# Transformer block: FFNs, gated mixing, cross-attention and a three-branch gated mixer

A Trainium2 kernel in Tile, and a series of changes to it. Each change is traced through the code, then its result is given.

Weights stream through `wr` tiles, and `split` turns each chunk into a high and a low part. `mm3` then forms a product from three TensorE matmuls. Side work is written as Python generators: `spawn` runs one to its first `yield`, and each `tick` steps every active generator once, so the tick counts fix where its instructions stand in the code. PSUM has eight 2 KiB banks per partition (the Trainium skill, "PSUM — Partial Sum Buffer"), and `pa` and `pb` take four each. The scheduler derives waits from the order of reads and writes in the code, and a tile takes a slot of its tag at its first write, in code order.

## The inputs

The reference program's inputs, by name, type and shape:

~~~text
x: float32 [1, 512, 1024]
mem: float32 [1, 256, 1024]
ffn1_w_gate: float32 [1, 1024, 2816]
ffn1_w_up: float32 [1, 1024, 2816]
ffn1_w_down: float32 [1, 2816, 1024]
ln1_g: float32 [1, 1024]
ln1_b: float32 [1, 1024]
w_in: float32 [1, 1024, 3072]
hg_lb_logits: float32 [2, 4, 128]
hg_norm_g: float32 [1, 128]
sg_ln_g: float32 [1, 4, 128]
sg_ln_b: float32 [1, 4, 128]
sg_w_s: float32 [1, 4, 128, 128]
sg_b_s: float32 [1, 4, 128]
w_out: float32 [1, 1024, 1024]
ln2_g: float32 [1, 1024]
ln2_b: float32 [1, 1024]
mem_ln_g: float32 [1, 1024]
mem_ln_b: float32 [1, 1024]
xa_w_q: float32 [1, 1024, 1024]
xa_w_k: float32 [1, 1024, 1024]
xa_w_v: float32 [1, 1024, 1024]
xa_w_o: float32 [1, 1024, 1024]
ln3_g: float32 [1, 1024]
ln3_b: float32 [1, 1024]
ffn2_w_gate: float32 [1, 1024, 2816]
ffn2_w_up: float32 [1, 1024, 2816]
ffn2_w_down: float32 [1, 2816, 1024]
ln4_g: float32 [1, 1024]
ln4_b: float32 [1, 1024]
c_2: float32 [1, 1024]
ctx_2: float32 [1, 256, 1024]
c_ctx_2: float32 [1024]
norm_g_2: float32 [1, 1024]
w_ada_2: float32 [1, 1024, 3072]
b_ada_2: float32 [1, 3072]
w_in_2: float32 [1, 1024, 8704]
q_norm_g_2: float32 [1, 64]
k_norm_g_2: float32 [1, 64]
rpb_2: float32 [1, 8, 15, 31]
conv_short_w_2: float32 [1, 3, 512]
conv_conf_w_2: float32 [1, 31, 512]
conv_conf_b_2: float32 [1, 512]
ln_conf_g_2: float32 [1, 512]
ln_conf_b_2: float32 [1, 512]
w_out_a_2: float32 [1, 512, 1024]
w_out_b_2: float32 [1, 512, 1024]
w_out_c_2: float32 [1, 512, 1024]
w_o_2: float32 [1, 1024, 1024]
~~~

## The kernel

This version passes the check below. Parts that the changes do not touch are left out, as marked.

~~~python
from contextlib import ExitStack
import numpy as np
import concourse.bass as bass
import concourse.tile as tile
from concourse import mybir
F32 = mybir.dt.float32
F32R = mybir.dt.float32r
I32 = mybir.dt.int32
U8 = mybir.dt.uint8
AF = mybir.ActivationFunctionType
ALU = mybir.AluOpType
AX = mybir.AxisListType
PSUM = bass.MemoryType.PSUM
P = 128
T = 512
NT = 4
D = 1024
KD = 8
FF = 2816
KF = 22
ALPHA = 2.0 ** 0.25
LN_EPS = 1e-5
EPS2 = 1e-6
NEG = -1e30
COLS = [
# ... lines 26 to 29 left out
COL = {}
# ... lines 31 to 34 left out
NCOL = _o
def weight_order():
    o = [("wgu1", f, i) for f in range(1, KF) for i in range(2)]
    half = lambda name, nk: [(name, n, c) for n in range(2) for c in range(nk // 2)]
    four = lambda name: [(name, c) for c in range(4)]
    o += half("wd1", KF) + four("w_v")
    o += [("w_in_f", m) for m in (4, 5, 6, 7, 0, 1, 2, 3)] + four("w_iv") + [("w_in_f", m) for m in range(8, 16)]
    o += [("xa_k", m) for m in range(KD)] + half("w_out", KD)
    o += [("xa_v", n, c) for n in range(2) for c in range(4)] + [("xa_q", m) for m in range(KD)] + half("xa_o", KD)
    o += [("wgu2", f, i) for f in range(KF) for i in range(2)] + half("wd2", KF)
    o += four("w2_v") + four("w2_k")
    o += [("w2_glu", m) for m in range(8)] + [("w2_b", m) for m in range(16)]
    def gates(b):
        r = []
        for j in range(KD):
            r.append(("w2_gate" + b, j))
            if j % 2 == 0:
                r.append(("w2_out" + b, j // 2))
        return r
    o += gates("b") + [("w2_cz", m) for m in range(4)] + four("w2_q")
    o += [("w2_az", m) for m in range(4)] + gates("c")
    o += [("w2_gatea", 0)]
    for j in range(KD):
        o += [("w2_gatea", j + 1)] if j + 1 < KD else []
        o += [("w2_outa", j // 2)] if j % 2 == 0 else []
    return o + half("w_o", KD)
def program(tc, io, tap=None, stage=99):
    nc = tc.nc
    V, S, G, TE, SY = nc.vector, nc.scalar, nc.gpsimd, nc.tensor, nc.sync
    with ExitStack() as es:
        pool = lambda name, bufs, **kw: es.enter_context(tc.tile_pool(name=name, bufs=bufs, **kw))
        cst = pool("cst", 1)
        wr = pool("wr", 4)
        ws = pool("ws", 4)
        a8 = pool("a8", 18)
        tp = pool("tp", 5)
        sm = pool("sm", 4)
        s1 = pool("s1", 16)
        pa = pool("pa", 4, space=PSUM)
        pb = pool("pb", 4, space=PSUM)
        cnt = [0]
        def nm(s):
            cnt[0] += 1
            return f"{s}{cnt[0]}"
        def slot(dt=F32, shape=(P, 4, T)):
            return a8.tile(list(shape), dt, tag="a8", name=nm("a"))
        def tmp(w=T, dt=F32):
            return tp.tile([P, w], dt, tag="t", name=nm("t"))
        def small(w, tag="s"):
            return (s1 if w == 1 else sm).tile([P, w], F32, tag=f"{tag}{w}", name=nm("s"))
        def bankA():
            return pa.tile([P, T], F32, tag="A", name=nm("pA"))
        def bankB():
            return pb.tile([P, T], F32, tag="B", name=nm("pB"))
        f32 = lambda ap: ap.bitcast(F32)
        blk = lambda ap, i: ap[:, i * P:(i + 1) * P]
        quad = lambda ap: ap.rearrange("p (j t) -> p j t", j=4)
        active = []
        def spawn(gen):
            if next(gen, active) is not active:
                active.append(gen)
        def tick():
            for g in list(active):
                if next(g, active) is active:
                    active.remove(g)
        def wait(n):
            for _ in range(n):
                yield
        def drain():
            while active:
                tick()
        def split(src, hi, lo):
            S.copy(out=hi, in_=src)
            V.tensor_sub(out=lo, in0=src, in1=f32(hi))
        def chunk(src, spare=False):
            raw = wr.tile([P, 1024], F32, tag="wr", name=nm("wr"))
            SY.dma_start(out=raw, in_=src)
            if spare:
                both = slot(F32R, (P, 2, 1024))
                hi, lo = both[:, 0], both[:, 1]
            else:
                hi = ws.tile([P, 1024], F32R, tag="wh", name=nm("wh"))
                lo = ws.tile([P, 1024], F32R, tag="wl", name=nm("wl"))
            split(raw, hi, lo)
            return hi, lo
        order = weight_order()
        ready = []
        used = [0]
        AHEAD = 1
        def use(name, *idx):
            i = used[0]
            assert order[i] == (name, *idx), (order[i], name, idx)
            used[0] += 1
            load(i + 1 + AHEAD)
            w = ready[i]
            ready[i] = None
            return w
        def load(upto, spare=False):
            while len(ready) < min(len(order), upto):
                n, *ix = order[len(ready)]
                ready.append(chunk(io[n][tuple(ix)], spare))
        def mm3(ps, lh, ll, rh, rl, first, last):
            TE.matmul(ps, lh, rh, start=first, stop=False)
            TE.matmul(ps, lh, rl, start=False, stop=False)
            TE.matmul(ps, ll, rh, start=False, stop=last)
        class Pair:
            def __init__(self, n, w=T):
                self.n = n
                self.per = 4 * T // w
                m = -(-n // self.per)
                self.h = [slot(F32R, (P, self.per, w)) for _ in range(m)]
                self.l = [slot(F32R, (P, self.per, w)) for _ in range(m)]
            def hi(self, k):
                return self.h[k // self.per][:, k % self.per]
            def lo(self, k):
                return self.l[k // self.per][:, k % self.per]
        class Order:
            def __init__(self, x, order):
                self.x, self.order = x, order
            def hi(self, k):
                return self.x.hi(self.order[k])
            def lo(self, k):
                return self.x.lo(self.order[k])
        def feat(ps, w, x, n=KD, w0=0):
            h, l = w
            for k in range(n):
                c = slice(w0 + k * P, w0 + (k + 1) * P)
                mm3(ps, h[:, c], l[:, c], x.hi(k), x.lo(k), k == 0, k == n - 1)
                if k % 4 == 3:
                    tick()
        def feat_halves(pss, wcs, normed):
            for i in range(2):
                c = slice(i * T // 2, (i + 1) * T // 2)
                x = normed.need(2 * i, 2 * i + 1)
                for ps, (h, l) in zip(pss, wcs):
                    for k in range(KD):
                        mm3(ps[:, c], blk(h, k), blk(l, k), x.hi(k)[:, c], x.lo(k)[:, c], k == 0, k == KD - 1)
                        if k % 4 == 3:
                            tick()
        def tok(ps, w, j, x, k, t, first, last):
            h, l = w
            c = slice(j * T, (j + 1) * T)
            s = slice(t * P, (t + 1) * P)
            mm3(ps, x.hi(k)[:, s], x.lo(k)[:, s], h[:, c], l[:, c], first, last)
        def tok_proj(name, idx, *parts, every=4):
            wcs = [use(name, *idx, c) for c in range(4)]
            for x, evac, nt in parts:
                for t in range(nt):
                    xt = x.need(t) if isinstance(x, Normed) else x
                    ps = bankA()
                    for k in range(KD):
                        tok(ps, wcs[k // 2], k % 2, xt, k, t, k == 0, k == KD - 1)
                        if k == KD - 1:
                            evac(t, ps)
                        if (k + 1) % every == 0:
                            tick()
        def keep(dst):
            return lambda t, ps: S.copy(out=dst[:, t], in_=ps)
        def rstd(var, eps, n=1, scale=1.0):
            w, y, t = small(n), small(n), small(n)
            V.tensor_scalar(out=w, in0=var, scalar1=float(0.5 * scale), scalar2=float(0.5 * eps), op0=ALU.mult, op1=ALU.add)
# ... lines 196 to 204 left out
            return y
        def rstd_start(var, eps, scale=1.0):
            w, r, y = small(1), small(1), small(1)
            V.tensor_scalar(out=w, in0=var, scalar1=float(-0.5 * scale), scalar2=float(-0.5 * eps), op0=ALU.mult, op1=ALU.add)
            V.reciprocal(out=r, in_=w)
            S.activation(out=y, in_=r, func=AF.Sqrt, scale=-0.5)
            return w, y
        def rstd_end(w, y):
            t, z = small(1), small(1)
            V.scalar_tensor_tensor(out=t, in0=y, scalar=w, in1=y, op0=ALU.mult, op1=ALU.mult)
            V.scalar_tensor_tensor(out=z, in0=t, scalar=1.5, in1=y, op0=ALU.add, op1=ALU.mult)
            return z
        def mean_var(parts):
            st = sm.tile([P, len(parts), 6], F32, tag=f"st{len(parts)}", name=nm("st"))
            for i, p in enumerate(parts):
                V.bn_stats(out=st[:, i], in_=p)
            mv = small(2, "mv")
            V.bn_aggr(out=mv, in_=st)
            return mv
        col = cst.tile([P, NCOL], F32, name="col")
        cc = lambda n, i=0, w=1: col[:, COL[n][0] + i:COL[n][0] + i + w]
        ident = cst.tile([P, P], F32, name="ident")
        masks = cst.tile([P, 6, P], U8, name="masks")
        ones = cst.tile([P, P], F32, name="ones")
        neg = cst.tile([P, 3, 32], F32, name="neg")
        lbt = cst.tile([P, 5, 4], F32, name="lbt")
        cs = cst.tile([P, 16], F32, name="cs")
        adaT = cst.tile([P, 24, 2], F32, name="adaT")
        modA = cst.tile([P, 2, KD], F32, name="modA")
        cwh = cst.tile([P, COL["cw"][1]], F32, name="cwh")
        def rows(*names):
            r = slot(F32, (P, 2, D))
            for i, n in enumerate(names):
                G.dma_start(out=r[:, i], in_=io[n].partition_broadcast(P))
            return r
        r01, r23 = slot(F32, (P, 2, D)), slot(F32, (P, 2, D))
        R = [r01[:, 0], r01[:, 1], r23[:, 0], r23[:, 1]]
        stats = {}
        def half_stats(t, n, r):
            if n == 0:
                stats[t] = sm.tile([P, 2, 6], F32, tag="stR", name=nm("st"))
            V.bn_stats(out=stats[t][:, n], in_=r)
        def to_feat(xs, x, t, scale, bias, bank=bankA):
            s = slice(t * P, (t + 1) * P)
            for half in range(2):
                ps = bank()
                for j in range(4):
                    TE.transpose(blk(ps, j), blk(xs, half * 4 + j), ident)
                hs = x.h[half] if x.per == 4 else x.h[0][:, half * 4:half * 4 + 4]
                ls = x.l[half] if x.per == 4 else x.l[0][:, half * 4:half * 4 + 4]
                raw = tmp()
                for j in range(4):
                    k = half * 4 + j
                    S.activation(out=blk(raw, j), in_=blk(ps, j), func=AF.Identity, scale=scale(k), bias=bias(k))
                S.copy(out=hs[:, :, s], in_=quad(raw))
                yield
                V.tensor_sub(out=ls[:, :, s], in0=quad(raw), in1=f32(hs[:, :, s]))
        class Normed:
            def __init__(self):
                self.x, self.done = None, set()
            def pair(self):
                if self.x is None:
                    self.x = Pair(KD)
                return self.x
            def need(self, *ts):
                while not self.done.issuperset(ts):
                    tick()
                return self.x
        def residual_norm(name, eps, late):
            gb = rows(name + "_g", name + "_b")
            out = Normed()
            g, b = (lambda k: cc(name + "_g", k)), (lambda k: cc(name + "_b", k))
            def finish(t):
                mv = small(2, "mv")
                V.bn_aggr(out=mv, in_=stats[t])
                w, y = rstd_start(mv[:, 1:2], eps)
                yield
                V.tensor_scalar(out=R[t], in0=R[t], scalar1=mv[:, 0:1], scalar2=rstd_end(w, y), op0=ALU.subtract, op1=ALU.mult)
                yield from wait(late)
                yield from to_feat(R[t], out.pair(), t, g, b)
                out.done.add(t)
            def affine():
                for t in range(NT):
                    tc.keep_in_program_order(V.tensor_mul(out=R[t], in0=R[t], in1=gb[:, 0]))
                    yield
                    tc.keep_in_program_order(V.tensor_add(out=R[t], in0=R[t], in1=gb[:, 1]))
                    yield
            out.affine = affine
            return out, finish
        def add_to(scale):
            def evac(t, n, ps):
                r = R[t][:, n * T:(n + 1) * T]
                V.scalar_tensor_tensor(out=r, in0=ps, scalar=scale, in1=r, op0=ALU.mult, op1=ALU.add)
                half_stats(t, n, r)
            return evac
        def down(name, x, nk, evac, finish=None, between=None):
            nch = nk // 2
            last = 3
            for n in range(2):
                bank = bankA if n == 0 else bankB
                pss = [bank() for _ in range(NT)]
                outer = nch if n == 0 else nch - last
                for c in range(outer):
                    wc = use(name, n, c)
                    for t in range(NT):
                        for j in range(2):
                            k = 2 * c + j
                            tok(pss[t], wc, j, x, k, t, k == 0, k == nk - 1)
                        if t % 2:
                            tick()
                if n == 0:
                    for t in range(NT):
                        evac(t, n, pss[t])
                    if between:
                        between()
                else:
                    wcs = [use(name, n, c) for c in range(outer, nch)]
                    if finish:
                        load(used[0] + 4, True)
                    for t in range(NT):
                        for i, wc in enumerate(wcs):
                            for j in range(2):
                                k = 2 * (outer + i) + j
                                tok(pss[t], wc, j, x, k, t, k == 0, k == nk - 1)
                            tick()
                        evac(t, n, pss[t])
                        if finish:
                            spawn(finish(t))
        def ffn(i, x, norm, first, inject=None, between=None):
            gs = [(slot(F32R), slot(F32R)) for _ in range(5)]
            gx = slot(F32R)
            class GP:
                def hi(self, k):
                    return gs[k // 4][0][:, k % 4] if k < 20 else gx[:, k - 20]
                def lo(self, k):
                    return gs[k // 4][1][:, k % 4] if k < 20 else gx[:, k - 18]
            g = GP()
            def act(f, pg, pu):
                s = tmp()
                S.activation(out=s, in_=pg, func=AF.Silu)
                V.tensor_mul(out=s, in0=s, in1=pu)
                split(s, g.hi(f), g.lo(f))
            for f in range(first(x, act), KF):
                x = x.x if isinstance(x, Normed) else x
                pg, pu = bankA(), bankA()
                feat(pg, use("wgu" + i, f, 0), x)
                feat(pu, use("wgu" + i, f, 1), x)
                act(f, pg, pu)
                if inject:
                    inject(f)
            normed, finish = norm()
            down("wd" + i, g, KF, add_to(0.5 / ALPHA), finish, between)
            return normed
        def load_start(x, act):
            xr = [slot(F32), slot(F32)]
            wt = [[], []]
            for half in range(2):
                for i in range(2):
                    raw = wr.tile([P, T], F32, tag="wr", name=nm("w0"))
                    SY.dma_start(out=raw, in_=io["wgu1"][0, i, :, half * T:(half + 1) * T])
                    if half == 0:
                        wt[i] = [ws.tile([P, 1024], F32R, tag=g, name=nm(g)) for g in ("wh", "wl")]
# ... lines 367 to 378 left out
        def halves_start(x, act):
            pss = [bankA() for _ in range(4)]
            feat_halves(pss, [use("wgu2", f, i) for f in range(2) for i in range(2)], x)
            for f in range(2):
                act(f, pss[2 * f], pss[2 * f + 1])
            spawn(x.affine())
            return 2
        oml, lb = lbt[:, 3], lbt[:, 4]
        def load_rest(f):
            if f == 4:
                for n, dst in (("cols", col), ("ident", ident), ("neg", neg)):
# ... lines 390 to 409 left out
        def conditioning(n, half):
            w = slot()
            SY.dma_start(out=w.rearrange("p (c j) n -> p c (j n)", c=2), in_=io["w_ada"][n, 2 * half:2 * half + 2].rearrange("c p f -> p c f"))
            for b in range(2):
                if half == 0:
                    acc[b] = tmp()
                for j in range(4):
                    k = 4 * half + j
                    s = cs[:, 8 * b + k:8 * b + k + 1]
                    if k == 0:
                        V.tensor_scalar(out=acc[b], in0=w[:, j], scalar1=s, scalar2=None, op0=ALU.mult)
                    else:
                        V.scalar_tensor_tensor(out=acc[b], in0=w[:, j], scalar=s, in1=acc[b], op0=ALU.mult, op1=ALU.add)
            if half == 1:
                spawn(columns(n, acc[0], acc[1]))
        def columns(n, *accs):
            for _ in range(8):
                yield
            ps = bankB()
            for b in range(2):
                for i in range(4):
                    TE.matmul(ps[:, 4 * b + i:4 * b + i + 1], blk(accs[b], i), ones[:, 0:1], start=True, stop=True)
            for b in range(2):
                V.tensor_add(out=adaT[:, 4 * n:4 * n + 4, b], in0=ps[:, 4 * b:4 * b + 4], in1=cc("ba", 4 * n, 4))
            if n == 5:
                for b in range(2):
                    V.scalar_tensor_tensor(out=modA[:, b], in0=adaT[:, 8:16, b], scalar=1.0, in1=cc("ng", 0, 8), op0=ALU.add, op1=ALU.mult)
        def dump():
            drain()
            for t in range(NT):
                SY.dma_start(out=io["out"][t * P:(t + 1) * P], in_=R[t])
        EPS1 = LN_EPS / ALPHA ** 2
        x1 = ffn("1", Pair(KD), lambda: residual_norm("ln1", EPS1, 5), load_start, load_rest)
        if stage == 1:
            x1.need(0, 1, 2, 3)
            spawn(x1.affine())
            return dump()
        sgw = slot()
        for i, n in enumerate(("sg_ln_g", "sg_ln_b", "sg_b_s")):
            G.dma_start(out=sgw[:, i], in_=io[n].partition_broadcast(P))
        wst = quad(sgw[:, 3])
        G.dma_start(out=wst, in_=io["sg_wT"])
        tri = tmp(P)
        G.dma_start(out=tri, in_=io["tri"])
        V.tensor_mul(out=wst, in0=wst, in1=tri[:, None, :].to_broadcast([P, 4, P]))
        mraw = slot(F32, (P, 6, P))
        G.dma_start(out=mraw, in_=io["masks"])
        G.tensor_copy(out=masks, in_=mraw)
        vs = slot()
        def sg_norm(t, ps):
# ... lines 460 to 472 left out
            V.tensor_add(out=vt, in0=vt, in1=sgw[:, 1])
        tok_proj("w_v", (), (x1, sg_norm, NT), every=2)
        spawn(x1.affine())
        x1 = x1.x
        FA, KA, QA, VA, GA = (slot() for _ in range(5))
        done = []
        def recur(g):
            two = lambda a: a[:, 2 * g:2 * g + 2].rearrange("p h t -> p (h t)")
            F, K, Q = two(FA), two(KA), two(QA)
            W = 2 * T
# ... lines 483 to 576 left out
            for e in range(2):
# ... lines 578 to 580 left out
                S.activation(out=QA[:, 2 * g + e], in_=pt, func=AF.Identity, scale=cc("hgn"))
        def both():
            yield from recur(0)
            yield from recur(1)
# ... lines 585 to 592 left out
        def raw_proj(dst, m0, g):
            ps = bankA()
            feat(ps, use("w_in_f", m0 + g), x1)
            S.copy(out=dst[:, g], in_=ps)
# ... lines 597 to 605 left out
        for g in range(4):
            raw_proj(GA, 12, g)
        mx = Pair(KD, 256)
        def memory(t):
            m = wr.tile([P, D], F32, tag="wr", name=nm("mem"))
            G.dma_start(out=m, in_=io["mem"][t * P:(t + 1) * P])
            st = sm.tile([P, 2, 6], F32, tag="stR", name=nm("st"))
            for n in range(2):
                V.bn_stats(out=st[:, n], in_=m[:, n * T:(n + 1) * T])
            mv = small(2, "mv")
            V.bn_aggr(out=mv, in_=st)
            V.tensor_scalar(out=m, in0=m, scalar1=mv[:, 0:1], scalar2=rstd(mv[:, 1:2], LN_EPS), op0=ALU.subtract, op1=ALU.mult)
            yield
            yield from to_feat(m, mx, t, lambda k: cc("mem_ln_g", k), lambda k: cc("mem_ln_b", k), bankB)
        for t in range(2):
            spawn(memory(t))
        drain()
        xo = Pair(KD)
        def spatial(g):
            S.activation(out=us[:, g], in_=us[:, g], func=AF.Gelu_apprx_tanh)
            yield
            ps = bankB()
            for n in range(4):
                TE.matmul(blk(ps, n), blk(vs[:, n], g), wst[:, g], start=True, stop=True)
            s = tmp()
            V.tensor_tensor(out=quad(s), in0=quad(ps), in1=sgw[:, 2, None, g * P:(g + 1) * P].to_broadcast([P, 4, P]), op=ALU.add)
            V.tensor_mul(out=s, in0=s, in1=us[:, g])
            split(s, xo.hi(4 + g), xo.lo(4 + g))
        for g in range(4):
            spawn(spatial(g))
        for h in range(4):
            S.activation(out=GA[:, h], in_=GA[:, h], func=AF.Silu)
        for h in range(4):
            V.tensor_mul(out=QA[:, h], in0=QA[:, h], in1=GA[:, h])
            split(QA[:, h], xo.hi(h), xo.lo(h))
        kx = Pair(KD, 256)
        for m in range(KD):
            ps = bankA()
            feat(ps[:, :256], use("xa_k", m), mx)
            split(ps[:, :256], kx.hi(m), kx.lo(m))
        drain()
        x2, finish = residual_norm("ln2", EPS1, 5)
        down("w_out", Order(xo, (0, 1, 4, 5, 6, 7, 2, 3)), KD, add_to(1.0 / ALPHA), finish)
        if stage == 2:
            x2.need(0, 1, 2, 3)
            spawn(x2.affine())
            return dump()
        vm = [slot(F32R, (P, 2, D)) for _ in range(2)]
        for n in range(2):
            tok_proj("xa_v", (n,), (mx, lambda t, ps: split(ps, vm[0][:, t, n * T:(n + 1) * T], vm[1][:, t, n * T:(n + 1) * T]), 2), every=2)
        qx = Pair(KD)
        ox = Pair(KD)
        def attend(h):
            ph = slot(F32, (P, 4, 256))
            for u in range(2):
                ps = bankB()
                for t in (2 * u, 2 * u + 1):
                    s = slice(t * P, (t + 1) * P)
                    o = ps[:, (t % 2) * 256:(t % 2 + 1) * 256]
                    for j in range(2):
                        k = 2 * h + j
                        mm3(o, qx.hi(k)[:, s], qx.lo(k)[:, s], kx.hi(k), kx.lo(k), j == 0, j == 1)
                    mxs, sums = small(1), small(1)
                    V.tensor_reduce(out=mxs, in_=o, axis=AX.X, op=ALU.max)
                    V.tensor_scalar(out=mxs, in0=mxs, scalar1=-1.0 / 16.0, scalar2=None, op0=ALU.mult)
                    p = ph[:, t]
                    S.activation(out=p, in_=o, func=AF.Exp, scale=1.0 / 16.0, bias=mxs, accum_out=sums)
                    V.reciprocal(out=sums, in_=sums)
                    V.tensor_scalar(out=p, in0=p, scalar1=sums, scalar2=None, op0=ALU.mult)
                yield
            yield
            pT = Pair(2, T)
            for j in range(2):
                ps = bankB()
                for t in range(NT):
                    TE.transpose(blk(ps, t), ph[:, t, j * P:(j + 1) * P], ident)
                split(ps, pT.hi(j), pT.lo(j))
            yield
            for d in range(2):
                ps = bankB()
                c = slice(h * 256 + d * P, h * 256 + (d + 1) * P)
                for j in range(2):
                    mm3(ps, vm[0][:, j, c], vm[1][:, j, c], pT.hi(j), pT.lo(j), j == 0, j == 1)
                split(ps, ox.hi(2 * h + d), ox.lo(2 * h + d))
        def split_q(m, ps):
            split(ps, qx.hi(m), qx.lo(m))
        pss = [bankA() for _ in range(4)]
        feat_halves(pss, [use("xa_q", m) for m in range(4)], x2)
        for m in range(4):
            split_q(m, pss[m])
        spawn(x2.affine())
        x2 = x2.x
        spawn(attend(0))
        for m in range(4, KD):
            ps = bankA()
            feat(ps, use("xa_q", m), x2)
            split_q(m, ps)
            if m % 2 == 0:
                spawn(attend(m // 2 - 1))
        tick()
        spawn(attend(3))
        drain()
        x3, finish = residual_norm("ln3", EPS1, 3)
        down("xa_o", ox, KD, add_to(1.0 / ALPHA), finish)
        if stage == 3:
            x3.need(0, 1, 2, 3)
            spawn(x3.affine())
            return dump()
        x4d = io["x4"]
        def normed(r, pair, t, which, bank):
            ss = small(2)
            for n in range(2):
                S.activation(out=tmp(), in_=r[:, n * T:(n + 1) * T], func=AF.Square, accum_out=ss[:, n:n + 1])
            yield
            s = small(1)
            V.tensor_add(out=s, in0=ss[:, 0:1], in1=ss[:, 1:2])
            w, y = rstd_start(s, EPS2, 1.0 / D)
            yield
            V.tensor_scalar(out=r, in0=r, scalar1=rstd_end(w, y), scalar2=None, op0=ALU.mult)
            yield
            yield from to_feat(r, pair(), t, lambda k: modA[:, which, k:k + 1], lambda k: adaT[:, k, which:which + 1], bank)
        def context():
            def chain(t, c):
                yield from normed(c, lambda: cx, t, 1, bankA)
            for t in range(2):
                c = wr.tile([P, D], F32, tag="wr", name=nm("ct"))
                G.dma_start(out=c, in_=io["ctx"][t * P:(t + 1) * P])
                spawn(chain(t, c))
        def norm4():
            gb = rows("ln4_g", "ln4_b")
            out = Normed()
            def finish(t):
                r = R[t]
                mv = small(2, "mv")
                V.bn_aggr(out=mv, in_=stats[t])
                w, y = rstd_start(mv[:, 1:2], EPS1)
                V.scalar_tensor_tensor(out=r, in0=r, scalar=mv[:, 0:1], in1=gb[:, 0], op0=ALU.subtract, op1=ALU.mult)
                yield
                V.scalar_tensor_tensor(out=r, in0=r, scalar=rstd_end(w, y), in1=gb[:, 1], op0=ALU.mult, op1=ALU.add)
                SY.dma_start(out=x4d[t * P:(t + 1) * P], in_=r)
                yield from normed(r, out.pair, t, 0, bankB)
                out.done.add(t)
            return out, finish
# ... lines 749 to 752 left out
        def head_norm(ps, dst):
            sq = tmp()
            S.activation(out=sq, in_=ps, func=AF.Square)
            ss = small(8)
            V.tensor_reduce(out=ss, in_=sq.rearrange("p (h d) -> p h d", d=64), axis=AX.X, op=ALU.add)
            rs = rstd(ss, EPS2, n=8, scale=1.0 / 64)
            V.tensor_mul(out=dst.rearrange("p (h d) -> p h d", d=64), in0=ps.rearrange("p (h d) -> p h d", d=64),
                         in1=rs[:, :, None].to_broadcast([P, 8, 64]))
        def normed_T(gain, extra, dst, by_column=False):
            def chain(t, ps):
                n = tmp()
                head_norm(ps, n)
                yield
                yield
                pt = bankB()
                for j in range(4):
                    o = blk(pt, j)
                    if by_column:
                        o = o.rearrange("p (c r i) -> p r c i", c=4, r=2)
                    TE.transpose(o, blk(n, j), ident)
                if by_column:
                    o = dst.rearrange("p j (c s) -> p j c s", c=4)[:, :, :, t * 32:(t + 1) * 32]
                    i = pt.rearrange("p (j c s) -> p j c s", j=4, c=4)
                else:
                    o, i = dst[:, :, t * P:(t + 1) * P], quad(pt)
                V.tensor_scalar(out=o, in0=i, scalar1=cc(gain), scalar2=extra, op0=ALU.mult, op1=ALU.mult)
            return lambda t, ps: spawn(chain(t, ps))
# ... lines 780 to 786 left out
        BAND = (0, 8, 24, 32)
# ... lines 788 to 794 left out
        def proj(name, i=0):
            ps = bankA()
            feat(ps, use("w2_" + name, i), x4)
            return ps
# ... lines 799 to 804 left out
        def taps():
            for j in range(4):
                w = lambda i: cwh[:, i * 4 + j:i * 4 + j + 1]
                V.tensor_scalar(out=u[:, j], in0=cin[:, j], scalar1=w(15), scalar2=cc("cb", j), op0=ALU.mult, op1=ALU.add)
                yield
                for i in range(31):
                    d = i - 15
                    if d:
                        a, b = max(0, -d), min(T, T - d)
                        V.scalar_tensor_tensor(out=u[:, j, a:b], in0=cin[:, j, a + d:b + d], scalar=w(i), in1=u[:, j, a:b], op0=ALU.mult, op1=ALU.add)
                        yield
        def convolve(n):
            t = taps()
            while True:
                for _ in range(n):
                    if next(t, active) is active:
                        return
                yield
# ... lines 823 to 838 left out
        M = [slot(), slot()]
        wout = {}
        def gate_of(b, j):
            ps = proj("gate" + b, j)
            s = tmp()
            S.activation(out=s, in_=ps, func=AF.Tanh, scale=0.5)
            return s
        def gated(b, j, y, s):
            if j % 2 == 0:
                wout[b] = use("w2_out" + b, j // 2)
            ps = bankB()
            feat(ps, wout[b], y, n=4, w0=(j % 2) * T)
            m = M[j // 4][:, j % 4]
            if b == "b":
                V.scalar_tensor_tensor(out=m, in0=s, scalar=1.0, in1=ps, op0=ALU.add, op1=ALU.mult)
            else:
                V.scalar_tensor_tensor(out=s, in0=s, scalar=1.0, in1=ps, op0=ALU.add, op1=ALU.mult)
                V.tensor_add(out=m, in0=m, in1=s)
            return m
# ... lines 858 to 862 left out
        drain()
        yc = Pair(4)
        un = slot()
        def conf_norm():
# ... lines 867 to 875 left out
            for j in range(4):
# ... lines 877 to 879 left out
                s = tmp()
                S.activation(out=s, in_=ps, func=AF.Silu, scale=cc("lcg", j), bias=cc("lcb", j))
                V.tensor_mul(out=s, in0=s, in1=cz[:, j])
                split(s, yc.hi(j), yc.lo(j))
                yield
        spawn(conf_norm())
        def load_bias(pr):
            b = slot(F32, (P, 3, 2, 256))
            for r in range(8):
                G.dma_start(out=b[r * 16:(r + 1) * 16].rearrange("p k h s -> p (k h) s"), in_=io["rpb"][pr, :, :, (7 - r) * 32:(15 - r) * 32])
            for k in range(3):
                o = b[:, k].rearrange("p h (r j) -> p (h r) j", j=32)
                V.tensor_tensor(out=o, in0=o, in1=neg[:, k, None, :].to_broadcast([P, 16, 32]), op=ALU.add)
            return b
        qT = slot()
        bias, po = {0: load_bias(0)}, {}
        tok_proj("w2_q", (), (x4, normed_T("qn", 0.125, qT, by_column=True), NT))
        az = slot()
        ya = Pair(4)
        grid = lambda ap: ap.rearrange("p (r c) -> p r c", c=64)
        def neighbours(pr, cb):
            kind = 0 if cb == 0 else 2 if cb == 3 else 1
            if cb == 0:
                po[pr] = bankB()
                if pr < 3:
                    bias[pr + 1] = load_bias(pr + 1)
            hs = [slice(0, 64), slice(64, 128)]
            pss = [bankA() for _ in range(2)]
            ss = [tmp() for _ in range(2)]
            for e in range(2):
                q = qT[hs[e], pr, cb * P:(cb + 1) * P]
                TE.matmul(pss[e][:, :256], q, grid(kT[hs[e], pr])[:, :, BAND[cb]:BAND[cb] + 32], start=True, stop=True)
                TE.matmul(pss[e][:, 256:], q, kc[hs[e], pr], start=True, stop=True)
            for e in range(2):
                ps, s = pss[e], ss[e]
                m1, m2, s1, s2 = (small(1) for _ in range(4))
                V.tensor_tensor_reduce(out=s[:, :256], in0=ps[:, :256], in1=bias[pr][:, kind, e], scale=1.0, scalar=-3e38, op0=ALU.add, op1=ALU.max, accum_out=m1)
                V.tensor_reduce(out=m2, in_=ps[:, 256:], axis=AX.X, op=ALU.max)
                V.tensor_scalar(out=m1, in0=m1, scalar1=m2, scalar2=-1.0, op0=ALU.max, op1=ALU.mult)
                S.activation(out=s[:, :256], in_=s[:, :256], func=AF.Exp, bias=m1, accum_out=s1)
                S.activation(out=s[:, 256:], in_=ps[:, 256:], func=AF.Exp, bias=m1, accum_out=s2)
                V.tensor_add(out=s1, in0=s1, in1=s2)
                V.reciprocal(out=s1, in_=s1)
                V.tensor_scalar(out=s, in0=s, scalar1=s1, scalar2=None, op0=ALU.mult)
            yield
            yield
            for e in range(2):
                pt = bankB()
                for i in range(4):
                    TE.transpose(blk(pt, i), blk(ss[e], i), ident)
                S.copy(out=ss[e], in_=pt)
            yield
            for i in range(4):
                for e in range(2):
                    hc = slice((2 * pr + e) * 64, (2 * pr + e + 1) * 64)
                    v = vb[cb // 2][:, (cb % 2) * 2 + i, hc] if i < 2 else vc[:, i - 2, hc]
                    TE.matmul(po[pr][hs[e], cb * P:(cb + 1) * P], v, blk(ss[e], i), start=i == 0, stop=i == 3)
            if cb == 3:
                y = tmp()
                per = lambda ap: ap.rearrange("p (r c i) -> p c r i", r=8, c=4)
                V.tensor_tensor(out=per(y), in0=po[pr].rearrange("p (c r i) -> p c r i", c=4, r=8), in1=per(az[:, pr]), op=ALU.mult)
                split(y, ya.hi(pr), ya.lo(pr))
        NA0 = 2
        def attention():
            for pr in range(4):
                for cb in range(4):
                    spawn(neighbours(pr, cb))
                    yield
                    yield
        for j in range(4):
            S.activation(out=az[:, j], in_=proj("az", j), func=AF.Silu)
            if j == NA0:
                spawn(attention())
        for j in range(KD):
            gated("c", j, yc, gate_of("c", j))
        s = gate_of("a", 0)
        drain()
        ym = Pair(KD)
        for j in range(KD):
            nxt = gate_of("a", j + 1) if j + 1 < KD else None
            m = gated("a", j, ya, s)
            split(m, ym.hi(j), ym.lo(j))
            s = nxt
        gate = slot(F32, (P, D))
        for half in range(2):
            ps = bankB()
            for j in range(4):
                dg = tmp(P)
                V.tensor_scalar(out=dg, in0=ident, scalar1=adaT[:, 16 + half * 4 + j, 0:1], scalar2=0.5, op0=ALU.mult, op1=ALU.mult)
                TE.matmul(blk(ps, j), ones, dg, start=True, stop=True)
            S.copy(out=gate[:, half * T:(half + 1) * T], in_=ps)
        r01, r23 = slot(F32, (P, 2, D)), slot(F32, (P, 2, D))
        X = [r01[:, 0], r01[:, 1], r23[:, 0], r23[:, 1]]
        for t in range(NT):
            G.dma_start(out=X[t], in_=x4d[t * P:(t + 1) * P])
        def out_evac(t, n, ps):
            c = slice(n * T, (n + 1) * T)
            s = tmp()
            V.tensor_mul(out=s, in0=ps, in1=gate[:, c])
            V.tensor_add(out=s, in0=s, in1=X[t][:, c])
            SY.dma_start(out=io["out"][t * P:(t + 1) * P, c], in_=s)
        down("w_o", ym, KD, out_evac)
        assert used[0] == len(order) and not active
def host_arrays(inp):
    a = {k: np.asarray(v) for k, v in inp.items()}
    f = {}
    flat = lambda n: np.ascontiguousarray(a[n].reshape(-1))
    x = a["x"][0]
    f["x"] = x
    f["xT"] = np.ascontiguousarray(x.T).reshape(KD, P, T)
    fm = lambda w: np.ascontiguousarray(w.reshape(w.shape[0] // P, P, w.shape[1] // P, P).transpose(2, 1, 0, 3)).reshape(w.shape[1] // P, P, w.shape[0])
    def tm(w):
        k, n = w.shape
        return np.ascontiguousarray(w.reshape(k // 256, 2, P, n // T, T).transpose(3, 0, 2, 1, 4)).reshape(n // T, k // 256, P, 2 * T)
# ... lines 994 to 1056 left out
def kernel(**inputs):
# ... lines 1058 to 1062 left out
    for name, arr in f.items():
        arr = np.ascontiguousarray(arr)
        arrays[f"in_{name}"] = arr
        io[name] = nc.dram_tensor(f"in_{name}", arr.shape, mybir.dt.from_np(arr.dtype), kind="ExternalInput").ap()
    io["x4"] = nc.dram_tensor("x4", (T, D), F32, kind="Internal").ap()
    io["out"] = nc.dram_tensor("out_0_dram", (T, D), F32, kind="ExternalOutput").ap()
# ... lines 1069 to 1073 left out
~~~

## The check

Each version is built for the chip and then run in the instruction-level simulator with its race detector on. The run must end, and the outputs must be finite and agree with the reference within bounds. A version can fail by a data race (a PSUM bank conflict among them), a semaphore race, a deadlock, NaN or inf, wrong values, a read of memory that it has not written, or a refusal by the build. The simulator fills memory that was never written with NaN and refuses most reads of bytes that still belong to an earlier tile. Tile gives a tile its slot at its first write; tiles of one tag take their slots in the order in which the code first writes them, while other ready work may be reordered; a deadlock over slots is found when the kernel is built.

## Change 1, to the kernel above

~~~diff
--- before.py
+++ after.py
@@ -69,7 +69,6 @@
         a8 = pool("a8", 18)
         tp = pool("tp", 5)
         sm = pool("sm", 4)
-        s1 = pool("s1", 16)
         pa = pool("pa", 4, space=PSUM)
         pb = pool("pb", 4, space=PSUM)
         cnt = [0]
@@ -81,7 +80,7 @@
         def tmp(w=T, dt=F32):
             return tp.tile([P, w], dt, tag="t", name=nm("t"))
         def small(w, tag="s"):
-            return (s1 if w == 1 else sm).tile([P, w], F32, tag=f"{tag}{w}", name=nm("s"))
+            return sm.tile([P, w], F32, tag=f"{tag}{w}", name=nm("s"))
         def bankA():
             return pa.tile([P, T], F32, tag="A", name=nm("pA"))
         def bankB():
@@ -97,24 +96,17 @@
             for g in list(active):
                 if next(g, active) is active:
                     active.remove(g)
-        def wait(n):
-            for _ in range(n):
-                yield
         def drain():
             while active:
                 tick()
         def split(src, hi, lo):
             S.copy(out=hi, in_=src)
             V.tensor_sub(out=lo, in0=src, in1=f32(hi))
-        def chunk(src, spare=False):
+        def chunk(src):
             raw = wr.tile([P, 1024], F32, tag="wr", name=nm("wr"))
             SY.dma_start(out=raw, in_=src)
-            if spare:
-                both = slot(F32R, (P, 2, 1024))
-                hi, lo = both[:, 0], both[:, 1]
-            else:
-                hi = ws.tile([P, 1024], F32R, tag="wh", name=nm("wh"))
-                lo = ws.tile([P, 1024], F32R, tag="wl", name=nm("wl"))
+            hi = ws.tile([P, 1024], F32R, tag="wh", name=nm("wh"))
+            lo = ws.tile([P, 1024], F32R, tag="wl", name=nm("wl"))
             split(raw, hi, lo)
             return hi, lo
         order = weight_order()
@@ -125,14 +117,12 @@
             i = used[0]
             assert order[i] == (name, *idx), (order[i], name, idx)
             used[0] += 1
-            load(i + 1 + AHEAD)
+            while len(ready) < min(len(order), i + 1 + AHEAD):
+                n, *ix = order[len(ready)]
+                ready.append(chunk(io[n][tuple(ix)]))
             w = ready[i]
             ready[i] = None
             return w
-        def load(upto, spare=False):
-            while len(ready) < min(len(order), upto):
-                n, *ix = order[len(ready)]
-                ready.append(chunk(io[n][tuple(ix)], spare))
         def mm3(ps, lh, ll, rh, rl, first, last):
             TE.matmul(ps, lh, rh, start=first, stop=False)
             TE.matmul(ps, lh, rl, start=False, stop=False)
@@ -270,7 +260,7 @@
                 while not self.done.issuperset(ts):
                     tick()
                 return self.x
-        def residual_norm(name, eps, late):
+        def residual_norm(name, eps):
             gb = rows(name + "_g", name + "_b")
             out = Normed()
             g, b = (lambda k: cc(name + "_g", k)), (lambda k: cc(name + "_b", k))
@@ -280,14 +270,14 @@
                 w, y = rstd_start(mv[:, 1:2], eps)
                 yield
                 V.tensor_scalar(out=R[t], in0=R[t], scalar1=mv[:, 0:1], scalar2=rstd_end(w, y), op0=ALU.subtract, op1=ALU.mult)
-                yield from wait(late)
+                yield
                 yield from to_feat(R[t], out.pair(), t, g, b)
                 out.done.add(t)
             def affine():
                 for t in range(NT):
-                    tc.keep_in_program_order(V.tensor_mul(out=R[t], in0=R[t], in1=gb[:, 0]))
+                    V.tensor_mul(out=R[t], in0=R[t], in1=gb[:, 0])
                     yield
-                    tc.keep_in_program_order(V.tensor_add(out=R[t], in0=R[t], in1=gb[:, 1]))
+                    V.tensor_add(out=R[t], in0=R[t], in1=gb[:, 1])
                     yield
             out.affine = affine
             return out, finish
@@ -319,8 +309,6 @@
                         between()
                 else:
                     wcs = [use(name, n, c) for c in range(outer, nch)]
-                    if finish:
-                        load(used[0] + 4, True)
                     for t in range(NT):
                         for i, wc in enumerate(wcs):
                             for j in range(2):
@@ -439,7 +427,7 @@
             for t in range(NT):
                 SY.dma_start(out=io["out"][t * P:(t + 1) * P], in_=R[t])
         EPS1 = LN_EPS / ALPHA ** 2
-        x1 = ffn("1", Pair(KD), lambda: residual_norm("ln1", EPS1, 5), load_start, load_rest)
+        x1 = ffn("1", Pair(KD), lambda: residual_norm("ln1", EPS1), load_start, load_rest)
         if stage == 1:
             x1.need(0, 1, 2, 3)
             spawn(x1.affine())
@@ -644,7 +632,7 @@
             feat(ps[:, :256], use("xa_k", m), mx)
             split(ps[:, :256], kx.hi(m), kx.lo(m))
         drain()
-        x2, finish = residual_norm("ln2", EPS1, 5)
+        x2, finish = residual_norm("ln2", EPS1)
         down("w_out", Order(xo, (0, 1, 4, 5, 6, 7, 2, 3)), KD, add_to(1.0 / ALPHA), finish)
         if stage == 2:
             x2.need(0, 1, 2, 3)
@@ -705,7 +693,7 @@
         tick()
         spawn(attend(3))
         drain()
-        x3, finish = residual_norm("ln3", EPS1, 3)
+        x3, finish = residual_norm("ln3", EPS1)
         down("xa_o", ox, KD, add_to(1.0 / ALPHA), finish)
         if stage == 3:
             x3.need(0, 1, 2, 3)
@@ -892,15 +880,17 @@
                 V.tensor_tensor(out=o, in0=o, in1=neg[:, k, None, :].to_broadcast([P, 16, 32]), op=ALU.add)
             return b
         qT = slot()
-        bias, po = {0: load_bias(0)}, {}
         tok_proj("w2_q", (), (x4, normed_T("qn", 0.125, qT, by_column=True), NT))
         az = slot()
         ya = Pair(4)
         grid = lambda ap: ap.rearrange("p (r c) -> p r c", c=64)
+        bias, po = {}, {}
         def neighbours(pr, cb):
             kind = 0 if cb == 0 else 2 if cb == 3 else 1
             if cb == 0:
                 po[pr] = bankB()
+                if pr == 0:
+                    bias[0] = load_bias(0)
                 if pr < 3:
                     bias[pr + 1] = load_bias(pr + 1)
             hs = [slice(0, 64), slice(64, 128)]
@@ -939,7 +929,6 @@
                 per = lambda ap: ap.rearrange("p (r c i) -> p c r i", r=8, c=4)
                 V.tensor_tensor(out=per(y), in0=po[pr].rearrange("p (c r i) -> p c r i", c=4, r=8), in1=per(az[:, pr]), op=ALU.mult)
                 split(y, ya.hi(pr), ya.lo(pr))
-        NA0 = 2
         def attention():
             for pr in range(4):
                 for cb in range(4):
@@ -948,7 +937,7 @@
                     yield
         for j in range(4):
             S.activation(out=az[:, j], in_=proj("az", j), func=AF.Silu)
-            if j == NA0:
+            if j == 0:
                 spawn(attention())
         for j in range(KD):
             gated("c", j, yc, gate_of("c", j))
~~~

This change gives width-1 `small` tiles to `sm`, drops the spare weight chunks, the extra waits and the `affine` order pins, and moves `load_bias(0)` and the attention start. Two things are to be checked: whether four slots of tag `s1` cover all chains in flight between `rstd_start` and `rstd_end`, and whether every `normed_T` chain writes `qT` before `neighbours(0, 0)` reads it.

`context` spawns two `normed` chains back to back, so each `tick` steps chain 0 and then chain 1. In one tick chain 0 writes `s`, `w`, `r`, `y`, then chain 1 does; `t` and `z` of `rstd_end` come a tick later. Each `s` is freed by the write of `w`, and chain 0's `r` by its Sqrt. Four slots then hold chain 0's `w` and `y` and chain 1's `w` and `r`.

Chain 1's `S.activation(out=y, in_=r, func=AF.Sqrt, scale=-0.5)` needs a fifth. Its `r` is freed only by this activation. Chain 0's `w` and `y` wait for `t` and `z`, which queue on the same tag behind this `y`, and chain 1's `w` waits for a still later `t`. The circle is closed.

`qT` is in order: the last `normed_T` chain reaches its second `yield` at the final tick of `tok_proj` and writes at k = 3 of `proj("az", 0)`, ahead of `spawn(attention())`. The build stops on the `s1` slots.

Verdict: it deadlocks.

Result: the version deadlocked.

~~~text
DeadlockException: Deadlock detected!
Tile s1231_8248 (needed by I-8251, InstActivation from kernel.py::200) is waiting for a slot of tag 's1' of pool 'sm' (bufs=4); all of that tag's slots are held by s1225_8238, s1227_8240, s1229_8246, s1230_8247.
Tile wh1348_8813 (needed by I-8815, InstTensorCopy from kernel.py::103) is waiting for a slot of tag 'wh' of pool 'ws' (bufs=4); all of that tag's slots are held by wh1272_8546, wh1339_8795, wh1342_8801, wh1345_8807.
Tile wr1380_9069 (needed by I-9070, InstDMACopy from kernel.py::107) is waiting for a slot of tag 'wr' of pool 'wr' (bufs=4); all of that tag's slots are held by ct1209_8200, ct1213_8207, wr1347_8811, wr1377_9063.
If the tiles on a line above must be live at the same time, raise bufs= for their tag or give some of them another tag.
[cut]
~~~

## Change 2, to the kernel above

~~~diff
--- before.py
+++ after.py
@@ -97,9 +97,6 @@
             for g in list(active):
                 if next(g, active) is active:
                     active.remove(g)
-        def wait(n):
-            for _ in range(n):
-                yield
         def drain():
             while active:
                 tick()
@@ -270,7 +267,7 @@
                 while not self.done.issuperset(ts):
                     tick()
                 return self.x
-        def residual_norm(name, eps, late):
+        def residual_norm(name, eps):
             gb = rows(name + "_g", name + "_b")
             out = Normed()
             g, b = (lambda k: cc(name + "_g", k)), (lambda k: cc(name + "_b", k))
@@ -280,7 +277,7 @@
                 w, y = rstd_start(mv[:, 1:2], eps)
                 yield
                 V.tensor_scalar(out=R[t], in0=R[t], scalar1=mv[:, 0:1], scalar2=rstd_end(w, y), op0=ALU.subtract, op1=ALU.mult)
-                yield from wait(late)
+                yield
                 yield from to_feat(R[t], out.pair(), t, g, b)
                 out.done.add(t)
             def affine():
@@ -439,7 +436,7 @@
             for t in range(NT):
                 SY.dma_start(out=io["out"][t * P:(t + 1) * P], in_=R[t])
         EPS1 = LN_EPS / ALPHA ** 2
-        x1 = ffn("1", Pair(KD), lambda: residual_norm("ln1", EPS1, 5), load_start, load_rest)
+        x1 = ffn("1", Pair(KD), lambda: residual_norm("ln1", EPS1), load_start, load_rest)
         if stage == 1:
             x1.need(0, 1, 2, 3)
             spawn(x1.affine())
@@ -644,7 +641,7 @@
             feat(ps[:, :256], use("xa_k", m), mx)
             split(ps[:, :256], kx.hi(m), kx.lo(m))
         drain()
-        x2, finish = residual_norm("ln2", EPS1, 5)
+        x2, finish = residual_norm("ln2", EPS1)
         down("w_out", Order(xo, (0, 1, 4, 5, 6, 7, 2, 3)), KD, add_to(1.0 / ALPHA), finish)
         if stage == 2:
             x2.need(0, 1, 2, 3)
@@ -705,7 +702,7 @@
         tick()
         spawn(attend(3))
         drain()
-        x3, finish = residual_norm("ln3", EPS1, 3)
+        x3, finish = residual_norm("ln3", EPS1)
         down("xa_o", ox, KD, add_to(1.0 / ALPHA), finish)
         if stage == 3:
             x3.need(0, 1, 2, 3)
@@ -892,15 +889,17 @@
                 V.tensor_tensor(out=o, in0=o, in1=neg[:, k, None, :].to_broadcast([P, 16, 32]), op=ALU.add)
             return b
         qT = slot()
-        bias, po = {0: load_bias(0)}, {}
         tok_proj("w2_q", (), (x4, normed_T("qn", 0.125, qT, by_column=True), NT))
         az = slot()
         ya = Pair(4)
         grid = lambda ap: ap.rearrange("p (r c) -> p r c", c=64)
+        bias, po = {}, {}
         def neighbours(pr, cb):
             kind = 0 if cb == 0 else 2 if cb == 3 else 1
             if cb == 0:
                 po[pr] = bankB()
+                if pr == 0:
+                    bias[0] = load_bias(0)
                 if pr < 3:
                     bias[pr + 1] = load_bias(pr + 1)
             hs = [slice(0, 64), slice(64, 128)]
@@ -939,7 +938,6 @@
                 per = lambda ap: ap.rearrange("p (r c i) -> p c r i", r=8, c=4)
                 V.tensor_tensor(out=per(y), in0=po[pr].rearrange("p (c r i) -> p c r i", c=4, r=8), in1=per(az[:, pr]), op=ALU.mult)
                 split(y, ya.hi(pr), ya.lo(pr))
-        NA0 = 2
         def attention():
             for pr in range(4):
                 for cb in range(4):
@@ -948,7 +946,7 @@
                     yield
         for j in range(4):
             S.activation(out=az[:, j], in_=proj("az", j), func=AF.Silu)
-            if j == NA0:
+            if j == 0:
                 spawn(attention())
         for j in range(KD):
             gated("c", j, yc, gate_of("c", j))
~~~

This change replaces the `late` waits in `residual_norm` by one `yield`, moves `load_bias(0)` into `neighbours`, and spawns `attention` after the first `az` projection instead of the third. Two things are to be checked: whether every `normed_T` chain has written its part of `qT` before `neighbours(0, 0)` reads it, and whether `az[:, pr]` is written before `neighbours(pr, 3)` multiplies by it.

`tok_proj("w2_q", ...)` spawns the t = 3 chain at `k == KD - 1`, and the tick after it takes the chain to its second `yield`. The next tick, at k = 3 inside `proj("az", 0)`, emits the transposes and the write of `qT`. `spawn(attention())` stands after that projection, so `neighbours(0, 0)` reads all four parts behind their writes. `bias[0]` is filled in that same step, ahead of its reader.

Count ticks from that spawn. Each `proj` gives two, so `az[:, 1]`, `az[:, 2]` and `az[:, 3]` are written after ticks 2, 4 and 6, and `az[:, 0]` before tick 0. `attention` starts one `neighbours` per two ticks, and its multiply comes three ticks after the start. For `cb == 3` that is ticks 9, 17, 25 and 33, all behind the four writes.

The single `yield` in `finish` only moves `to_feat` earlier. It still follows the normalisation of `R[t]`, and `need` still waits for `out.done`. The pair still gets its `a8` slots: at `w_out`, `R` 2, `gb` 1, `xo` 4, `mx` 2, `kx` 2, the spare chunks 3 and the pair 4 make 18 of 18, and at `wd1` eight of the 11 slots of the FFN input are last read before `finish(0)` is spawned. After `xa_o` just `finish(3)` still needs banks, and `pss[2]` and `pss[3]` reuse those of its two halves. `attention` already ran beside the fourth `az` projection, so that overlap is not new. Every read finds its data.

Verdict: it passes the check.

Result: the version passed the check.

## Change 3, to the kernel above

~~~diff
--- before.py
+++ after.py
@@ -280,7 +280,7 @@
                 w, y = rstd_start(mv[:, 1:2], eps)
                 yield
                 V.tensor_scalar(out=R[t], in0=R[t], scalar1=mv[:, 0:1], scalar2=rstd_end(w, y), op0=ALU.subtract, op1=ALU.mult)
-                yield from wait(late)
+                yield
                 yield from to_feat(R[t], out.pair(), t, g, b)
                 out.done.add(t)
             def affine():
~~~

This change makes `finish` in `residual_norm` yield once, instead of `late` times, between normalising `R[t]` and starting `to_feat`. Two things are to be checked: whether the `a8` slots for `out.pair()` can be had while `down` still reads its input and the spare chunks are live, and whether every `bankA` tile of `to_feat` gets a slot alongside the four `pss` of `feat_halves`.

`out.pair()` is four of the 18 `a8` slots. At `wd1`, `R` holds 2, `gb` 1, the FFN input of `down` 11 and the spare chunks 3, which makes 17. The eight outer chunks of n = 1 read k = 0 to 15 before `finish(0)` is spawned, so eight of the 11 come free without any `to_feat`. At `w_out` the sum is `R` 2, `gb` 1, `xo` 4, `mx` 2, `kx` 2, spare 3 and the pair 4: exactly 18. At `xa_o` it is 2 + 1 + 4 + 3 + 4 = 14.

After its spawn `finish` takes four ticks: normalise, half 0, half 1, done. After `w_out` the two `xa_v` calls give 16 ticks before `feat_halves`. After `xa_o` only `finish(3)` still needs banks. Its first two ticks fall in the loop of `pss[0]` and the third in that of `pss[1]`, so tag `A` is first written by `pss[0]`, half 0, `pss[1]`, half 1, `pss[2]`, `pss[3]`. The last two reuse the halves' banks once the activations have read them. Every tile gets a slot.

Verdict: it passes the check.

Result: the version passed the check.

## Change 4, to the kernel above

~~~diff
--- before.py
+++ after.py
@@ -69,7 +69,6 @@
         a8 = pool("a8", 18)
         tp = pool("tp", 5)
         sm = pool("sm", 4)
-        s1 = pool("s1", 16)
         pa = pool("pa", 4, space=PSUM)
         pb = pool("pb", 4, space=PSUM)
         cnt = [0]
@@ -81,7 +80,7 @@
         def tmp(w=T, dt=F32):
             return tp.tile([P, w], dt, tag="t", name=nm("t"))
         def small(w, tag="s"):
-            return (s1 if w == 1 else sm).tile([P, w], F32, tag=f"{tag}{w}", name=nm("s"))
+            return sm.tile([P, w], F32, tag=f"{tag}{w}", name=nm("s"))
         def bankA():
             return pa.tile([P, T], F32, tag="A", name=nm("pA"))
         def bankB():
~~~

This change removes the pool `s1` with its sixteen buffers and takes width-1 `small` tiles from `sm`, which has four per tag. Two things are to be checked: whether four slots hold every `w`, `r` and `y` live at once when the `normed` chains of `context` advance together, and whether `m1`, `m2`, `s1` and `s2` in `neighbours` get slots without a circular wait.

In `normed` a chain writes `s`, `w`, `r` and `y` in one step and `t` and `z` in the next. `context` spawns two such chains, and one `tick` steps both, so the first writes on tag `s1` run: four of chain 0, four of chain 1, then `t`, `z` of chain 0. `s` dies when `w` is written, and `r` when `y` is. After chain 1's `V.reciprocal(out=r, in_=w)` the four slots hold `w` and `y` of chain 0 and `w` and `r` of chain 1.

Chain 1's `y` now waits. Its `r` is released only by the Sqrt that writes `y`; chain 0's pair is released by `rstd_end`, whose `t` must be placed after `y`; chain 1's `w` needs a later `t` still. No slot can return.

`neighbours` alone would fit: `m2` is freed by the `V.tensor_scalar` on `m1`, `m1` by the two Exps, `s2` by the sum and `s1` by the scaling, and on this tag these instructions touch just those four tiles, which have the four slots before the next four ask. The deadlock is in `context`.

Verdict: it deadlocks.

Result: the version deadlocked.

~~~text
DeadlockException: Deadlock detected!
Tile s1222_8239 (needed by I-8242, InstActivation from kernel.py::209) is waiting for a slot of tag 's1' of pool 'sm' (bufs=4); all of that tag's slots are held by s1216_8229, s1218_8231, s1220_8237, s1221_8238.
Tile wr1269_8551 (needed by I-8552, InstDMACopy from kernel.py::110) is waiting for a slot of tag 'wr' of pool 'wr' (bufs=4); all of that tag's slots are held by ct1200_8191, ct1204_8198, wr1265_8541, wr1267_8546.
If the tiles on a line above must be live at the same time, raise bufs= for their tag or give some of them another tag.
  line 1068, in kernel: with tile.TileContext(nc) as tc:
~~~

## Change 5, on top of change 2

~~~diff
--- before.py
+++ after.py
@@ -81,7 +81,7 @@
         def tmp(w=T, dt=F32):
             return tp.tile([P, w], dt, tag="t", name=nm("t"))
         def small(w, tag="s"):
-            return (s1 if w == 1 else sm).tile([P, w], F32, tag=f"{tag}{w}", name=nm("s"))
+            return sm.tile([P, w], F32, tag=f"{tag}{w}", name=nm("s"))
         def bankA():
             return pa.tile([P, T], F32, tag="A", name=nm("pA"))
         def bankB():
@@ -103,15 +103,11 @@
         def split(src, hi, lo):
             S.copy(out=hi, in_=src)
             V.tensor_sub(out=lo, in0=src, in1=f32(hi))
-        def chunk(src, spare=False):
+        def chunk(src):
             raw = wr.tile([P, 1024], F32, tag="wr", name=nm("wr"))
             SY.dma_start(out=raw, in_=src)
-            if spare:
-                both = slot(F32R, (P, 2, 1024))
-                hi, lo = both[:, 0], both[:, 1]
-            else:
-                hi = ws.tile([P, 1024], F32R, tag="wh", name=nm("wh"))
-                lo = ws.tile([P, 1024], F32R, tag="wl", name=nm("wl"))
+            hi = ws.tile([P, 1024], F32R, tag="wh", name=nm("wh"))
+            lo = ws.tile([P, 1024], F32R, tag="wl", name=nm("wl"))
             split(raw, hi, lo)
             return hi, lo
         order = weight_order()
@@ -122,14 +118,12 @@
             i = used[0]
             assert order[i] == (name, *idx), (order[i], name, idx)
             used[0] += 1
-            load(i + 1 + AHEAD)
+            while len(ready) < min(len(order), i + 1 + AHEAD):
+                n, *ix = order[len(ready)]
+                ready.append(chunk(io[n][tuple(ix)]))
             w = ready[i]
             ready[i] = None
             return w
-        def load(upto, spare=False):
-            while len(ready) < min(len(order), upto):
-                n, *ix = order[len(ready)]
-                ready.append(chunk(io[n][tuple(ix)], spare))
         def mm3(ps, lh, ll, rh, rl, first, last):
             TE.matmul(ps, lh, rh, start=first, stop=False)
             TE.matmul(ps, lh, rl, start=False, stop=False)
@@ -282,9 +276,9 @@
                 out.done.add(t)
             def affine():
                 for t in range(NT):
-                    tc.keep_in_program_order(V.tensor_mul(out=R[t], in0=R[t], in1=gb[:, 0]))
+                    V.tensor_mul(out=R[t], in0=R[t], in1=gb[:, 0])
                     yield
-                    tc.keep_in_program_order(V.tensor_add(out=R[t], in0=R[t], in1=gb[:, 1]))
+                    V.tensor_add(out=R[t], in0=R[t], in1=gb[:, 1])
                     yield
             out.affine = affine
             return out, finish
@@ -316,8 +310,6 @@
                         between()
                 else:
                     wcs = [use(name, n, c) for c in range(outer, nch)]
-                    if finish:
-                        load(used[0] + 4, True)
                     for t in range(NT):
                         for i, wc in enumerate(wcs):
                             for j in range(2):
~~~

This change takes width-1 `small` tiles from `sm`, loads every weight chunk into `wh` and `wl` with no spare `a8` slots, and removes the order pins in `affine`. Two things are to be checked: whether the fifth chunk around `tok_proj` and `feat_halves` gets its slots without a circular wait, and whether four `s1` slots cover the chains in flight between `rstd_start` and `rstd_end`.

Four `use` calls in `tok_proj` or `feat_halves` also load a fifth chunk, whose `wh` and `wl` need the slots of chunk 0. Chunk 0 is last read by matmuls at the last t, or at i = 1. Their inputs and `bankA` tiles do not stand behind the fifth chunk, so by itself this wait ends.

`small(1)` now draws on `sm`, four slots for tag `s1`; the pool `s1` is left without tiles. `context` spawns two `normed` chains that one `tick` steps in turn. Chain 0 writes `s`, `w`, `r`, `y` and keeps `w` and `y` for `rstd_end`, a tick later. Chain 1 then writes `s`, `w` and `r`; `s` is free again, so `w`, `y`, `w`, `r` fill the four slots.

The Sqrt that writes chain 1's `y` finds none. `r` waits for that Sqrt, chain 0's `w` and `y` wait for a `t` behind `y` on the tag, and chain 1's `w` for a later `t`. The circle holds both `ct` tiles in `wr` as well, and the build reports a deadlock.

Verdict: it deadlocks.

Result: the version deadlocked.

~~~text
DeadlockException: Deadlock detected!
Tile s1231_8251 (needed by I-8254, InstActivation from kernel.py::201) is waiting for a slot of tag 's1' of pool 'sm' (bufs=4); all of that tag's slots are held by s1225_8241, s1227_8243, s1229_8249, s1230_8250.
Tile wh1348_8816 (needed by I-8818, InstTensorCopy from kernel.py::104) is waiting for a slot of tag 'wh' of pool 'ws' (bufs=4); all of that tag's slots are held by wh1272_8549, wh1339_8798, wh1342_8804, wh1345_8810.
Tile wr1380_9072 (needed by I-9073, InstDMACopy from kernel.py::108) is waiting for a slot of tag 'wr' of pool 'wr' (bufs=4); all of that tag's slots are held by ct1209_8203, ct1213_8210, wr1347_8814, wr1377_9066.
If the tiles on a line above must be live at the same time, raise bufs= for their tag or give some of them another tag.
[cut]
~~~
